# A change to a kernel

A Trainium2 kernel in raw Bass. Each change is traced through the code before it is run; then its result is given, and at the end why.

## The inputs

From the reference program:

~~~python
D_MODEL = 1024
BATCH = 1
SEQ = 256
DEPTH = 1
D_MIX = D_MODEL
D_MLSTM = D_MIX // 2
D_DIFF = D_MIX - D_MLSTM
ML_HEADS = 4
ML_HD = D_MLSTM // ML_HEADS
CONV_W = 4
CHUNK = 128
DA_HEADS = 4
DA_VD = D_DIFF // DA_HEADS
DA_QD = DA_VD // 2
Q_BLOCK = 128
REL_BUCKETS = 32
REL_MAX_DIST = 128
N_GROUPS = 4
EXP_PER_GROUP = 8
N_EXPERTS = N_GROUPS * EXP_PER_GROUP
TOP_K_FINE = 2
D_FF_EXP = 512
EPS = 1e-6
SUBLN_EPS = 1e-5
IN_COLS = 3 * D_MLSTM + 3 * D_DIFF
DEPTH_2 = 2
SSD_D_INNER = D_MODEL
SSD_HEADDIM = 64
SSD_HEADS = SSD_D_INNER // SSD_HEADDIM
SSD_GROUPS = 2
SSD_HPG = SSD_HEADS // SSD_GROUPS
SSD_STATE = 128
SSD_CONV = 4
SSD_CHUNK = 128
SSD_CONV_DIM = SSD_D_INNER + 2 * SSD_GROUPS * SSD_STATE
RET_HEADS = 4
RET_QK_DIM = 128
RET_HEAD_V = D_MODEL // RET_HEADS
RET_CHUNK = 128
ROPE_BASE = 10000.0
ATT_Q_HEADS = 16
ATT_KV_HEADS = 2
ATT_GROUP = ATT_Q_HEADS // ATT_KV_HEADS
ATT_HEAD_DIM = D_MODEL // ATT_Q_HEADS
WINDOW = 128
ATT_BLOCK = 128
N_BRANCH = 3
D_FF = 2816
def setup_inputs(seed=0):
    out = dict(first_inputs(seed))
    for name, value in second_inputs(seed + 1).items():
        if name != "x":
            out[name + "_2"] = value
    return out
def setup_inputs(seed=0):
    import zlib
    import numpy as np
    out = dict(_drawn_inputs(seed))
    spreads = {}
    factors = {'b_rg': 2.87, 'attn_sinks_2': 6.082}
    for name, (base, spread) in spreads.items():
        noise = np.random.default_rng([zlib.crc32(name.encode()), seed]).standard_normal(out[name].shape)
        drawn = base * np.exp(spread * noise) if base else spread * noise
        out[name] = __import__('jax').numpy.asarray(drawn.astype(out[name].dtype))
    for name, factor in factors.items():
        out[name] = (out[name] * factor).astype(out[name].dtype)
    return out
~~~

## The kernel

This version passes the check below. Parts that the changes do not touch are left out, as marked.

~~~python
from contextlib import ExitStack, contextmanager
import math
import concourse.bass as bass
import numpy as np
from concourse import mybir
P = 128
T = 256
TT = T // P
D = 1024
KT = D // P
UNIT = 2048
SLOTS = 6
# ... lines 13 to 21 left out
QUAD = 4
QUADS = EXPERTS // QUAD
LAM_INIT = 0.8 - 0.6 * math.exp(-0.3 * 0)
EPS = 1e-6
# ... lines 26 to 31 left out
CONV_T = 12
RET_H = 4
ATT_H = 16
ATT_D = 64
# ... lines 36 to 52 left out
FIRST = [("g2", KT), ("convw", 16), ("convb", 4), ("mnorm", 4), ("mskip", 4), ("wgate", 12 * GATE_ROWS),
         ("bi", 1), ("bf", 1), ("lam", 256), ("danorm", 1), ("wroute", KT * 36), ("broute", 36),
# ... lines 55 to 59 left out
    out, at = {}, 0
# ... lines 61 to 64 left out
def place(jobs, banks):
    where, uses = {}, [0] * banks
    for i, name in enumerate(jobs):
        if name is None:
            continue
# ... lines 70 to 74 left out
FIRST_JOBS = ([f"n1.{i}" for i in range(4)]
# ... lines 76 to 78 left out
              + ["kd.1", "gcol", "bc.0", "bc.1"]
# ... lines 80 to 84 left out
              + [f"n2.{i}" for i in range(4)] + ["route", "rank"])
PROJECTIONS = [f"{s}.{i}" for s in ("c", "v", "qd", "kd", "vd", "z") for i in range(2)]
OUT_SPLIT = [f"out.{n}.{u}" for u in range(2) for n in range(2)]
FIRST_SPLIT = PROJECTIONS[1:] + OUT_SPLIT
# ... lines 89 to 99 stand in the diff
            ("d_var", 1), ("ym", 1), ("y_lo", 1), ("unit_lo", 1), ("dn", 1), ("ym", 1), ("y_lo", 1), ("unit_lo", 1), ("y_lo", 1), ("unit_lo", 1),
# ... lines 101 to 107 stand in the diff
def with_skips(jobs):
    return [n for job in jobs for n in ([None, job] if job in [f"f1.in.{i}.a" for i in SKIPPED] else [job])]
LAYER_JOBS = ([f"f1.n.{i}" for i in range(4)] + with_skips(ffn_in_jobs("f1"))
              + [f"f1.out.{n}.{t}" for n in range(2) for t in range(2)]
# ... lines 112 to 171 left out
    def bank(self, job):
        return self.where[job][0]
    def count(self, job, extra):
        b, use = self.where[job]
        n = self.base[b] + use + extra
        return n if self.l is None else self.l * self.uses[b] + n
    def full(self, job):
        return self.full_sems[self.bank(job)]
    def free(self, job):
        return self.free_sems[self.bank(job)]
    def filled(self, job):
        return self.full(job), self.count(job, 1)
    def drained(self, job):
        return self.free(job), self.count(job, 1)
    def claim(self, pe, job):
        b, use = self.where[job]
        if self.base[b] + use:
            pe.wait_ge(self.free(job), self.count(job, 0))
    def claimed_after(self, job, held):
        (b, use), (of, held_use) = self.where[job], self.where[held]
# ... lines 192 to 194 left out
class Units:
    def __init__(self, landed_sems, parts_sem, units, slots, base, parts_base, B, l=None):
        self.landed_sems, self.parts_sem, self.base, self.B, self.l = landed_sems, parts_sem, base, B, l
# ... lines 198 to 210 left out
    def landed(self, name):
# ... lines 212 to 227 left out
class Flags:
    def __init__(self, make, prefix, per, l=None, before={}):
        self.make, self.prefix, self.per, self.l, self.before = make, prefix, per, l, before
        self.sems, self.raised, self.asked = {}, {}, {}
    def sem(self, name):
        if name not in self.sems:
            self.sems[name] = self.make(f"{self.prefix}{name}")
        return self.sems[name]
    def __getitem__(self, name):
        self.raised[name] = self.raised.get(name, 0) + 1
        return self.sem(name)
    def at(self, name, k=1):
        self.asked[name] = max(k, self.asked.get(name, 0))
        n = k + self.before.get(name, 0)
        assert n > 0, name
        return self.sem(name), (n if self.l is None else self.l * self.per.get(name, 1) + n)
# ... lines 244 to 248 left out
class Progress:
# ... lines 250 to 256 left out
    def sem(self, name):
        if name not in self.loads:
            self.loads[name] = self.make(name)
        return self.loads[name]
    def __getitem__(self, name):
        engine = self.where[name][0]
        self.raised[engine].append(name)
        return self.sems[engine]
    def at(self, name, k=1):
        engine, counts = self.where[name]
        return self.sems[engine], counts[k - 1]
    def settle(self):
        for engine, names in self.flat.items():
            assert self.raised[engine] == names, (engine, self.raised[engine])
class Chain:
    def __init__(self, engine, sem, base=0, per=0, l=None):
        self.engine, self.sem, self.base, self.per, self.l, self.n = engine, sem, base, per, l, 0
    def __call__(self, ins):
        self.n += 1
        n = self.base + self.n
        ins.then_inc(self.sem, 1)
        self.engine.wait_ge(self.sem, n if self.l is None else self.l * self.per + n)
def bc(ap, shape):
    while len(ap.shape) < len(shape):
        ap = ap.unsqueeze(len(ap.shape))
    return ap.to_broadcast(shape)
def split(ap, n):
    return ap.rearrange("p (n b) -> p n b", n=n)
class Memory:
    def __init__(self, area):
        self.area, self.at, self.high = area, 0, 0
    def take(self, n):
        ap = self.area[:, self.at:self.at + n]
# ... lines 290 to 297 stand in the diff
    pool.tensor_tensor(out, out, minus_half, ALU.pow).then_inc(flag, 1)
def inverse_root(pool, step, out, sums, minus_half, width, eps, flag):
    step(pool.tensor_scalar(out, sums, 1.0 / width, eps, ALU.mult, ALU.add))
    pool.tensor_tensor(out, out, minus_half, ALU.pow).then_inc(flag, 1)
def turn_rows(pe, B, names, ps, src, ident, F, f):
    for job in names:
        B.claim(pe, job)
    for t in range(TT):
        pe.wait_ge(*F.at(f"{f}.xn", t + 1))
        for i, job in enumerate(names):
# ... lines 308 to 329 stand in the diff
def project_columns(pe, B, U, ps, ring, job, unit, moving, ready=None):
    B.claim(pe, job)
    pe.wait_ge(*U.landed(unit))
    w = ring[U.slot(unit)].rearrange("p (k n) -> p k n", k=KT)
    for c in range(2):
        for k in range(KT):
            if ready and c == 0:
                pe.wait_ge(*ready[k])
            mm = pe.matmul(ps[B.bank(job)][:, c * T:(c + 1) * T], w[:, k, c * P:(c + 1) * P], moving[:, k, :],
                           start=k == 0, stop=k == KT - 1)
    mm.then_inc(B.full(job), 1)
def project_rows(pe, B, U, ps, ring, jobs, units, held):
    for u, unit in enumerate(units):
        pe.wait_ge(*U.landed(unit))
        w = ring[U.slot(unit)].rearrange("p (k n) -> p k n", k=KT // 2)
        for t in range(TT):
            if u == 0:
                B.claim(pe, jobs[t])
            for k in range(KT // 2):
                kk = u * (KT // 2) + k
                mm = pe.matmul(ps[B.bank(jobs[t])][:], held[:, kk, t * P:(t + 1) * P], w[:, k, :],
                               start=kk == 0, stop=kk == KT - 1)
# ... lines 352 to 355 left out
def expert_load(sp, m, landed, experts, u, quad):
    block = [u in units for units in BLOCKS].index(True)
    at = BLOCKS[block].index(u) * UNIT
    sp.dma_start(m.expert_slots[slot_of(u)], experts[quad, block, :, at:at + UNIT]).then_inc(landed[landing(u)], 16)
def load_units(sp, U, ring, source, ring_read=None, after_first=None, wait_too=None):
    for i, name in enumerate(U.names):
        if wait_too:
            wait_too(i)
        before = U.before(i)
        if before is not None:
            sp.wait_ge(*U.given_back(U.names[before]))
        elif U.l is not None:
            name_before = U.names[U.last(U.slots[i])]
            sp.wait_ge(*(U.given_back_by_layer_before(name_before) if U.ends[name_before] is None else ring_read))
        sp.dma_start(ring[U.slots[i]], source(i)).then_inc(U.landed_sems[U.slots[i]], 16)
# ... lines 371 to 378 stand in the diff
        earlier = [n for n in FIRST_SPLIT[:FIRST_SPLIT.index(name)] if HIGH_HOME[n] == home]
        if earlier:
            act.wait_ge(*U.given_back(earlier[-1]))
        act.wait_ge(*U.landed(name))
        act.activation(m.high[home], m.ring[U.slot(name)], ACT.Copy).then_inc(F["unit_hi"], 1)
    def evict(job, dst):
        act.wait_ge(*B.filled(job))
        act.activation(dst, split(ps[B.bank(job)][:], 2) if len(dst.shape) == 3 else ps[B.bank(job)][:],
                       ACT.Copy).then_inc(B.free(job), 1)
# ... lines 388 to 394 stand in the diff
    first_unit("v.0")
    act.wait_ge(*F.at("lam_dots", 2))
    act.activation(m.lam[:, 2:4], m.lam[:, 0:2], ACT.Exp).then_inc(F["lam_exp"], 1)
    first_unit("v.1")
# ... lines 399 to 401 left out
    act.wait_ge(*F.at("conv", 4))
    act.activation(m.cv, m.cv, ACT.Silu).then_inc(F["cact"], 1)
# ... lines 404 to 412 left out
    step(act.activation(m.frow[1][0:4, :], m.frow[1][0:4, :], ACT.Exp, scale=-1.0))
# ... lines 414 to 421 left out
    act.activation(m.em, m.gcol[:, 8:16], ACT.Exp, scale=-1.0).then_inc(F["em"], 1)
    for h in range(H1):
        act.wait_ge(*B.drained(f"bc.{h // 2}"))
# ... lines 425 to 442 left out
    def gate(i):
        job = f"z.{i}"
        act.wait_ge(*B.filled(job))
        act.activation(m.ez[:, 2 * i:2 * i + 2, :], split(ps[B.bank(job)][:], 2), ACT.Tanh, scale=0.5).then_inc(B.free(job), 1)
    def whole(c, scale):
        act.activation(m.yhi_first_r[:, c, :], m.yT[:, c, :], ACT.Copy, scale=scale).then_inc(F["y_hi"], 1)
# ... lines 449 to 456 left out
    whole(slice(0, 2), 0.5)
    gate(1)
    act.wait_ge(*F.at("ym", 2))
    whole(slice(2, 4), 0.5)
# ... lines 461 to 463 left out
    whole(slice(4, 8), 1.0)
# ... lines 465 to 469 left out
    act.activation(m.junk, m.x[:, 0, :], ACT.Square, scale=D ** -0.5, accum_out=m.ss[:, 0:1]).then_inc(F["n2.ss"], 1)
# ... lines 471 to 473 left out
    act.wait_ge(*F.at("n2.ss"))
    act.activation(m.junk, m.x[:, 1, :], ACT.Square, scale=D ** -0.5, accum_out=m.ss[:, 1:2]).then_inc(F["n2.ss"], 1)
# ... lines 476 to 481 left out
def raw_columns(copy, eng, B, ps, m, F, odd, t, flag):
    for i in range(odd, 4, 2):
        job = f"n2.{i}"
        eng.wait_ge(*(F.at("xturned", i + 1) if t == 0 else B.filled(job)))
        dst, bank = m.hT[:, 2 * i:2 * i + 2, t * P:(t + 1) * P], half_of(ps, B, job, t)
        ins = copy(dst, bank, ACT.Copy) if odd else copy(dst, bank)
# ... lines 488 to 497 stand in the diff
    inverse_root(pool, step, m.dv, m.dv, m.half[:, 0:8], P, SUBLN_EPS, F["d_rstd"])
    for t in range(TT):
        pool.wait_ge(*F.at("n2.ss", t + 1))
        root_of_mean_of(pool, step, m, m.ss, t, F["n2.rstd"])
# ... lines 502 to 509 stand in the diff
        slot = U.slot(name)
        dve.wait_ge(*F.at("unit_hi", FIRST_SPLIT.index(name) + 1))
        dve.tensor_tensor(m.ring_r[slot], m.ring[slot], m.high[HIGH_HOME[name]].bitcast(F32),
# ... lines 513 to 519 stand in the diff
    first_unit("c.1")
    dve.wait_ge(F.sem("params"), 16)
    for i in range(2):
        dve.tensor_tensor_reduce(m.lamj[:, i * 64:(i + 1) * 64], p["lam"][:, i * 128:i * 128 + 64],
                                 p["lam"][:, i * 128 + 64:i * 128 + 128], 1.0, 0.0, ALU.mult, ALU.add,
                                 m.lam[:, i:i + 1]).then_inc(F["lam_dots"], 1)
    wroute = p["wroute"].rearrange("p (k n) -> p k n", k=KT)
    dve.tensor_tensor(wroute, wroute, bc(p["g2"], [P, KT, 36]), ALU.mult).then_inc(F["wroute"], 1)
    for i in range(2):
# ... lines 529 to 532 left out
        dve.wait_ge(*F.at("pad"))
        for h in (2 * i, 2 * i + 1):
            causal_conv(dve, step, m.cv[:, h, :], m.cpad[:, h, :], p["convw"][:, 4 * h:4 * h + 4],
                        p["convb"][:, h:h + 1], F["conv"])
# ... lines 537 to 548 left out
    dve.wait_ge(*F.at("cact"))
    for h in range(H1):
        dve.tensor_scalar(m.cv[:, h, :], m.cv[:, h, :], p["mskip"][:, h:h + 1], None, ALU.mult).then_inc(F["skip"], 1)
    dve.wait_ge(*F.at("lam_exp"))
# ... lines 553 to 567 left out
        job = f"bc.{i}"
        dve.wait_ge(*B.filled(job))
        spread_and_mask(dve, split(ps[B.bank(job)][:], 2), m.me[:, 2 * i:2 * i + 2, :], m.c["mask"], B.free(job))
    scale = 64 ** -0.5
# ... lines 572 to 574 left out
        job = f"ds0.{c}"
# ... lines 576 to 581 left out
    for hp in range(2):
        for c in range(2):
            job = f"ds1.{hp}.{c}"
            dve.wait_ge(*B.filled(job))
            dst = m.dp[1][:, c, 2 * hp:2 * hp + 2, :]
# ... lines 587 to 591 left out
            dve.tensor_reduce(m.dmax[:, n:n + 2], dst, AX.X, ALU.max, negate=True).then_inc(F["ds_max"], 1)
# ... lines 593 to 616 left out
    for t in range(TT):
        job = f"num.{t}"
        dve.wait_ge(*B.filled(job))
        dve.tensor_tensor(m.hm[:, 4 * t:4 * t + 4, :], split(ps[B.bank(job)][:], 4),
                          bc(m.den[:, 4 * t:4 * t + 4], [P, 4, P]), ALU.mult).then_inc(B.free(job), 1)
# ... lines 622 to 624 left out
        job = f"daT.{i}"
# ... lines 626 to 633 left out
        job = f"hT.{i}"
# ... lines 635 to 661 left out
    dve.tensor_tensor(m.ydh, m.ydh, bc(m.dv, [P, 8, P]), ALU.mult).then_inc(F["dn"], 1)
# ... lines 663 to 665 left out
        job = f"ydT.{i}"
# ... lines 667 to 682 left out
    def normal_rows(t):
        for n in range(2):
            dve.wait_ge(*B.drained(f"out.{n}.{t}"))
        dve.wait_ge(*F.at("n2.rstd", t + 1))
        dve.tensor_scalar(m.xn[:, t, :], m.x[:, t, :], m.ss[:, t:t + 1], None, ALU.mult).then_inc(F["n2.xn"], 1)
    normal_rows(0)
    dve.wait_ge(*F.at("n2.rstd", 2))
# ... lines 690 to 692 left out
def causal_conv(dve, step, out, padded, w, b, flag):
    step(dve.tensor_scalar(out, padded[:, 0:T], w[:, 0:1], b, ALU.mult, ALU.add))
    for j in range(1, 4):
        ins = dve.scalar_tensor_tensor(out=out, in0=padded[:, j:j + T], scalar=w[:, j:j + 1], in1=out,
                                       op0=ALU.mult, op1=ALU.add)
        if j < 3:
            step(ins)
    ins.then_inc(flag, 1)
def later_taps(dve, step, out, padded, w, flag):
    for j in range(1, 4):
        ins = dve.scalar_tensor_tensor(out=out, in0=padded[:, j:j + T], scalar=w[:, j:j + 1], in1=out,
                                       op0=ALU.mult, op1=ALU.add)
        if j < 3:
            step(ins)
    ins.then_inc(flag, 1)
def spread_and_mask(dve, bank, out, mask, flag):
    both = mask.unsqueeze(1).to_broadcast([P, 2, P])
    dve.tensor_tensor(out[:, :, 0:P], bank[:, :, 0:P], both, ALU.add)
    dve.tensor_copy(out[:, :, P:T], bank[:, :, P:T])
    dve.tensor_tensor(out[:, :, T:T + P], bank[:, :, P:T], both, ALU.add).then_inc(flag, 1)
def centre(dve, step, x, stat, width, flag):
    step(dve.tensor_reduce(stat, x, AX.X, ALU.add, negate=True))
    step(dve.tensor_scalar(stat, stat, 1.0 / width, None, ALU.mult))
    dve.tensor_tensor(x, x, bc(stat, list(x.shape)), ALU.add).then_inc(flag, 1)
def first_tensor(pe, m, ps, B, U, F):
    ident = m.c["ident"]
    ring = m.ring
    pe.wait_ge(F.sem("const_in"), 16)
    turn_rows(pe, B, [f"n1.{i}" for i in range(4)], ps, m.xn, ident, F, "n1")
    def first_unit(name, k):
        pe.wait_ge(*F.at("unit_lo", FIRST_SPLIT.index(name) + 1))
# ... lines 724 to 727 left out
    def turn_tokens(name, src):
        for i in range(2):
            pe.wait_ge(*B.drained(f"{src}.{i}"))
        for t in range(TT):
            job = f"{name}.{t}"
            B.claim(pe, job)
            for h in range(H1):
                mm = pe.transpose(ps[B.bank(job)][:, h * P:(h + 1) * P], m.cols[src][:, h, t * P:(t + 1) * P], ident)
            mm.then_inc(B.full(job), 1)
    def turn_heads(name, src, ready):
        pe.wait_ge(*F.at(ready))
        for i in range(2):
            job = f"{name}.{i}"
            B.claim(pe, job)
            for k in range(2):
                for t in range(TT):
# ... lines 744 to 751 stand in the diff
    pe.wait_ge(F.sem("params"), 16)
    pe.wait_ge(*F.at("cact"))
    for name, w in (("mq", m.p["wmq"]), ("mk", m.p["wmk"])):
        for i in range(2):
# ... lines 756 to 769 left out
    for k in range(12):
        src = m.cols[("mq", "mk", "v")[k // 4]]
        mm = pe.matmul(ps[B.bank("gates")][0:GATE_ROWS, 0:T], wgate[:, k, :], src[:, k % 4, :], start=k == 0, stop=k == 11)
# ... lines 773 to 778 left out
    for half, row in enumerate((m.frow[0], m.frow[5])):
        for t in range(TT):
            o = half * 8 + t * 4
            mm = pe.transpose(ps[B.bank("gcol")][:, o:o + 4], row[0:4, t * P:(t + 1) * P], ident[0:4, 0:4])
    mm.then_inc(B.full("gcol"), 1)
    for i in range(2):
        spread_rows(pe, B, ps, f"bc.{i}", m.frow[4], ident, 4, 2 * i)
# ... lines 786 to 791 left out
    for h in range(H1):
        for c in range(2):
            half = slice(c * 64, c * 64 + 64)
# ... lines 795 to 798 left out
    for hp in range(2):
        for c in range(2):
            B.claim(pe, f"ds1.{hp}.{c}")
        for k in range(2):
            for c in range(2):
                job, half, h = f"ds1.{hp}.{c}", slice(c * 64, c * 64 + 64), 2 * hp + k
# ... lines 805 to 817 left out
        job = f"num.{t}"
# ... lines 819 to 833 left out
    for i in range(3):
        job = f"daT.{i}"
        B.claim(pe, job)
        pe.wait_ge(*F.at("da", 1 if i == 0 else 2))
        for k in range(4):
            src = m.dp[0][:, 0, k, :] if i == 0 else m.dp[1][:, 0, 2 * (i - 1) + k // 2, (k % 2) * P:(k % 2 + 1) * P]
# ... lines 840 to 848 left out
        job = f"dout.{t}"
# ... lines 850 to 866 left out
    def out_part(n, t, u, ks):
        parts = first_unit(f"out.{n}.{u}", KT // 2)
        for k in ks:
            kk = u * (KT // 2) + k
# ... lines 871 to 873 left out
    for half in range(2):
# ... lines 875 to 894 left out
    wroute = m.p["wroute"].rearrange("p (k n) -> p k n", k=KT)
# ... lines 896 to 916 left out
    bank = ps[B.bank(job)]
# ... lines 918 to 922 left out
        mm = pe.matmul(ps[B.bank(job)][:, k * T:(k + 1) * T], ident[0:n, first + k:first + k + 1].to_broadcast([n, P]),
                       rows[0:n, :], start=True, stop=True)
# ... lines 925 to 932 left out
    bank, chosen, before, ones = ps[B.bank("rank")], m.r.chosen, m.c["before"], m.c["ones"][:, 0:P]
# ... lines 934 to 949 left out
        ins = dve.scalar_tensor_tensor(out=r.lg[:, t, :], in0=ps[B.bank("route")][:, t * 36:(t + 1) * 36],
                                       scalar=m.ss[:, t:t + 1], in1=m.p["broute"], op0=ALU.mult, op1=ALU.add)
# ... lines 952 to 956 left out
    full = [P, TT, GROUPS, PER_GROUP]
# ... lines 958 to 963 left out
    step(dve.scalar_tensor_tensor(out=r.le, in0=r.hot1, scalar=NEG, in1=r.le, op0=ALU.mult, op1=ALU.add))
# ... lines 965 to 974 left out
    bank = ps[B.bank("rank")]
    step(dve.scalar_tensor_tensor(out=r.rank, in0=bank[:, 0:64].rearrange("p (t e) -> p t e", t=TT), scalar=1.0,
                                  in1=r.chosen, op0=ALU.add, op1=ALU.mult))
# ... lines 978 to 981 left out
        ins = dve.tensor_tensor(r.ranks[:, t, EXPERTS:PASSES * EXPERTS].rearrange("p (q e) -> p q e", q=PASSES - 1),
                                r.rank[:, t, :].unsqueeze(1).to_broadcast([P, PASSES - 1, EXPERTS]),
                                bc(m.c["first"][:, 1:], [P, PASSES - 1, EXPERTS]), ALU.subtract)
# ... lines 985 to 1005 left out
        ins = dve.tensor_copy(r.gates[:, t, EXPERTS:].rearrange("p (q e) -> p q e", q=PASSES - 1),
                              r.gates[:, t, 0:EXPERTS].unsqueeze(1).to_broadcast([P, PASSES - 1, EXPERTS]))
# ... lines 1008 to 1037 left out
def moe_select(dve, m, out, turn):
    at = turn * QUAD
    cols = m.r.ranks[:, :, bass.ds(at, QUAD)]
    o = out.rearrange("p t (e s) -> p t e s", e=QUAD)
    for t in range(TT):
        ins = dve.tensor_tensor(o[:, t], m.c["slot"].rearrange("p (e s) -> p e s", e=QUAD),
                                bc(cols[:, t, :], [P, QUAD, CAP]), ALU.is_equal)
# ... lines 1045 to 1098 left out
def moe_gather(pe, m, ps, M):
    for g in range(2):
        for k in range(4):
            kk = 4 * g + k
# ... lines 1103 to 1106 left out
def moe_tensor(pe, m, ps, F, M, landed):
    ident = m.c["ident"]
# ... lines 1109 to 1119 left out
    with pe.Fori(0, turns) as i:
        pe.wait_ge(M["hidden"], since(i))
        for first, bank in ((0, GATE), (UP_UNIT, UP)):
# ... lines 1123 to 1144 left out
        def sums(n):
# ... lines 1146 to 1220 left out
def unit_hi(act, m, U, F, names, j, his):
# ... lines 1222 to 1225 left out
def unit_lo(dve, m, U, F, f, names, j, his):
# ... lines 1227 to 1233 left out
def split_columns(pe, B, ps, job, parts, moving, ready=None):
    for c in range(2):
        mm = column_half(pe, B, ps, job, parts, moving, c, ready)
    mm.then_inc(B.full(job), 1)
def column_half(pe, B, ps, job, parts, moving, c, ready=None):
# ... lines 1239 to 1248 left out
    for c, job in enumerate(jobs):
        B.claim(pe, job)
        bank = ps[B.bank(job)]
# ... lines 1252 to 1258 left out
def whole_half(pe, B, U, ps, m, job, unit, t, ready=None, between=None):
# ... lines 1260 to 1283 left out
        job = f"{f}.n.{i}"
# ... lines 1285 to 1290 left out
def turned(B, F, f, i, t):
    return F.at("turned", TURNED_BEFORE[f] + i + 1) if t == 0 else B.filled(f"{f}.n.{i}")
def half_of(ps, B, job, t):
    return split(ps[B.bank(job)][:], 2)[:, :, t * P:(t + 1) * P]
# ... lines 1295 to 1311 left out
        job = f"{f}.out.{n}.{t}"
# ... lines 1313 to 1323 left out
        for kk in (2 * i, 2 * i + 1):
# ... lines 1325 to 1368 left out
def ffn_columns_scalar(act, m, ps, B, F, f, gain, t):
    for i in (1, 3):
        job = f"{f}.n.{i}"
        act.wait_ge(*turned(B, F, f, i, t))
        bank = half_of(ps, B, job, t)
        for k in range(2):
            kk = 2 * i + k
            ins = act.activation(m.hfull[:, kk, t * P:(t + 1) * P], bank[:, k, :], ACT.Copy, scale=gain[:, kk:kk + 1])
        ins.then_inc(F["whole_act"] if t == 0 else B.free(job), 1)
def ffn_parts_scalar(act, m, B, F, f):
    for t in range(TT):
        tokens = slice(t * P, (t + 1) * P)
# ... lines 1381 to 1392 left out
        job = f"{f}.out.{n}.{t}"
# ... lines 1394 to 1402 left out
def ffn_vector(dve, step, m, ps, B, U, F, f, gain, post, next_unit, next_columns, post_landed=None):
# ... lines 1404 to 1437 left out
        job, c = f"{f}.n.{i}", slice(2 * i, 2 * i + 2)
# ... lines 1439 to 1441 left out
def ffn_parts_vector(dve, m, F, f):
    for t in range(TT):
        tokens = slice(t * P, (t + 1) * P)
# ... lines 1445 to 1452 left out
        job = f"{f}.out.{n}.{t}"
# ... lines 1454 to 1468 left out
def root_of_mean_of(pool, step, m, out, t, flag):
    step(pool.tensor_tensor(out[:, t:t + 1], out[:, t:t + 1], m.c["eps"][:, 0:1], ALU.add))
    pool.tensor_tensor(out[:, t:t + 1], out[:, t:t + 1], m.half[:, 0:1], ALU.pow).then_inc(flag, 1)
# ... lines 1472 to 1492 left out
def mix_tensor(pe, m, ps, B, U, F):
    ident, ring = m.c["ident"], m.ring
    moving = [x.rearrange("p t k n -> p k t n") for x in (m.mh_r, m.mhlo_r)]
    def part_rows(job, parts, u, t, held, ready=None, between=None):
        for k in range(KT // 2):
            kk = u * (KT // 2) + k
# ... lines 1499 to 1547 left out
        job = f"xbc.{i}"
# ... lines 1549 to 1568 left out
    def mid_columns(job, held, ready=None):
# ... lines 1570 to 1581 left out
    for half, row in enumerate((m.drow[0], m.drow[1])):
# ... lines 1583 to 1591 left out
        job = f"xst.{i}"
# ... lines 1593 to 1624 left out
        job = f"sy.{i}"
# ... lines 1626 to 1654 left out
        job = f"rT.{i}"
# ... lines 1656 to 1664 left out
        mm = pe.transpose(ps[B.bank("avT")][:, t * P:(t + 1) * P], m.akv[:, T + t * P:T + (t + 1) * P], ident)
# ... lines 1666 to 1668 left out
    def scores(t, groups):
        per, keys = (4, P) if t == 0 else (2, T)
        for g in groups:
            for kv in range(2):
                B.claim(pe, f"as.{t}.{kv}.{g}")
            for k in range(per):
                for kv in range(2):
                    job, half = f"as.{t}.{kv}.{g}", slice(kv * 64, kv * 64 + 64)
# ... lines 1677 to 1703 left out
        job = f"{name}.{b}.{i}"
# ... lines 1705 to 1745 left out
def mix_columns_scalar(act, m, ps, B, F, t):
    for i in range(4):
        act.wait_ge(*turned(B, F, "mx", i, t))
        bank = half_of(ps, B, f"mx.n.{i}", t)
        for k in range(2):
            kk = 2 * i + k
            ins = act.activation(m.mh_r[:, t, kk, :], bank[:, k, :], ACT.Copy, scale=m.lp["gmix"][:, kk:kk + 1])
        ins.then_inc(F["mx.hi"], 1)
def mix_scalar(act, step, m, ps, B, U, F, next_unit, next_columns):
# ... lines 1755 to 1779 left out
    for i in range(6):
        job = f"xbc.{i}"
# ... lines 1782 to 1789 left out
        for n in (2 * i, 2 * i + 1):
            ins = act.activation(m.xc[:, n, :], m.xpad[:, n, 0:T], ACT.Identity, bias=lp["convb"][:, n:n + 1],
                                 scale=lp["convw"][:, 4 * n:4 * n + 1])
# ... lines 1793 to 1809 left out
        job = f"z.{i}"
# ... lines 1811 to 1816 left out
        job = f"cb.{g}"
# ... lines 1818 to 1831 left out
    act.activation(m.omean, m.ov, ACT.Copy, scale=-1.0 / T).then_inc(F["o_mean"], 1)
    step(act.activation(m.oshift, m.ov, ACT.Copy, scale=-T ** -1.5))
    for n in range(TT * RET_H):
        ins = act.activation(m.osqh[:, n, :], m.roh[:, n, :], ACT.Square, scale=T ** -0.5, bias=m.oshift[:, n:n + 1],
                             accum_out=m.ov[:, n:n + 1])
# ... lines 1837 to 1845 left out
    def queries(i):
        job = f"aq.{i}"
        act.wait_ge(*B.filled(job))
        act.activation(m.aq[:, 2 * i:2 * i + 2, :], split(ps[B.bank(job)][:], 2), ACT.Copy,
                       scale=ATT_D ** -0.5).then_inc(B.free(job), 1)
# ... lines 1851 to 1859 left out
        ins = act.activation(m.rgh[:, n, :], m.rgh[:, n, :], ACT.Copy, scale=m.ov[:, n:n + 1])
# ... lines 1861 to 1873 left out
        job = f"g.{b}.{i}"
# ... lines 1875 to 1886 left out
    for i in range(4):
        job = f"rT.{i}"
        act.wait_ge(*B.filled(job))
        for k in range(2):
            n = 2 * i + k
            ins = act.activation(m.yret[:, n, :], ps[B.bank(job)][:, k * T:(k + 1) * T], ACT.Copy,
                                 scale=lp["gret"][:, n:n + 1])
# ... lines 1894 to 1899 left out
        ins = act.activation(m.yhi_r[1][:, k, :], m.zT[:, k, :], ACT.Copy, scale=lp["gssd"][:, k:k + 1])
# ... lines 1901 to 1923 left out
    act.activation(m.srs, m.srs, ACT.Exp, scale=-0.5).then_inc(F["ssd_rs"], 1)
# ... lines 1925 to 1960 left out
    at = 2 * ((i + 2) % 4)
    return m.sg[:, at:at + 2, :]
def turned_probs(eng, m, ps, B, F, t, kv, j, s):
    job = f"ap.0.{kv}.{j}" if t == 0 else f"ap.1.{kv}.{j}.{s}"
# ... lines 1965 to 1969 left out
    dst = m.pT[:, n * 512:(n + 1) * 512]
# ... lines 1971 to 1977 left out
def mix_columns_vector(dve, step, m, ps, B, F, t):
    for i in range(4):
        job = f"mx.n.{i}"
        dve.wait_ge(*F.at("mx.hi", 4 * t + i + 1))
        bank = half_of(ps, B, job, t)
        for k in range(2):
            kk = 2 * i + k
# ... lines 1985 to 2042 left out
    for at in (32, 64, 96):
# ... lines 2044 to 2249 left out
def lay_out(sb, both):
# ... lines 2251 to 2264 left out
    with both(F32) as sb_f32:
        m.xn = split(sb_f32("rows", TT * D), TT)
        hT, ring, area = sb_f32("columns", KT * T), sb_f32("ring", SLOTS * UNIT), sb_f32("work", total)
# ... lines 2268 to 2285 left out
    W = Memory(area)
# ... lines 2287 to 2360 left out
    W = Memory(area)
# ... lines 2362 to 2369 left out
    W = Memory(area)
# ... lines 2371 to 2392 left out
    conv = W.take(CONV_T * (T + 3) + CONV_T * T)
# ... lines 2394 to 2406 left out
    turned = W.take(KT * T)
# ... lines 2408 to 2417 left out
def build(nc, x, const, first, second, layer, post, post2, normf, w_first, w_experts, w_layers, out):
    with ExitStack() as ctx:
        def sb(name, shape, dt):
            return ctx.enter_context(nc.sbuf_tensor(name, shape, dt))
        def sem(name):
            return ctx.enter_context(nc.semaphore(name))
# ... lines 2424 to 2429 left out
        full = [sem(f"bank{b}_full") for b in range(BANKS)]
        free = [sem(f"bank{b}_read") for b in range(BANKS)]
        landed = [sem(f"slot{s}_landed") for s in range(SLOTS)]
        parts = sem("unit_parts_read")
        F = Progress(sem, FIRST_ORDER)
        B1 = Banks(full, free, FIRST_JOBS, [0] * BANKS)
        U1 = Units(landed, parts, FIRST_UNITS, FIRST_SLOTS, [0] * SLOTS, LAYER_PARTS, B1)
        M = {n: sem(f"moe_{n}") for n in ("sel", "selg", "gathered", "columns", "used", "gate_silu", "dve_step", "hidden",
                                          "turned", "selgT", "hid_turned", "hidT", "rows", "summed", "added")}
        gained = sem("gained_rows")
        flags = {}
        first_layer = Flags(lambda n: flags[n] if n in flags else flags.setdefault(n, sem(n)), "b_", {})
        steps = {n: sem(f"{n}_step") for n in ("pool", "act", "dve")}
        layer_loads, table_loads, post_loads, post2_loads = [sem(n) for n in ("layer_loads", "table_loads", "post_loads",
                                                                              "post2_loads")]
        experts_landed = [sem(f"expert_slot{u}_landed") for u in range(EXPERT_SLOTS)]
        def layer_parts(l):
            B = Banks(full, free, LAYER_JOBS, B1.after(), l)
            U = Units(landed, parts, LAYER_UNITS, LAYER_SLOTS, *U1.after(), B, l)
            G = Flags(lambda n: flags[n] if n in flags else flags.setdefault(n, sem(n)), "b_", LAYER_PER, l, LAYER_BEFORE)
            return B, U, G
        raised = [{} for _ in range(LAYERS)]
        def close(G):
            for n, k in G.raised.items():
                raised[G.l][n] = raised[G.l].get(n, 0) + k
# ... lines 2455 to 2461 stand in the diff
                    expert_load(sp, m, experts_landed, w_experts, first_in(slot), 0)
            load_units(sp, U1, m.ring, lambda i: w_first[i],
                       after_first={2: lambda: sp.dma_start(m.first_area, first).then_inc(F.sem("params"), 16),
                                    SLOTS - 1: fill_free})
            turns = moe_loads(sp, m, B1, U1, F, M, experts_landed, w_experts)
            sp.wait_ge(M["used"], turns * LOADS + 2)
            sp.sem_inc(F.sem("const_in"), 1)
            def last_experts(i):
                if i == min(SECOND_IN.values()):
                    sp.wait_ge(M["used"], turns * LOADS + max(SECOND_IN) + 1)
            for l in range(LAYERS):
                B, U, G = layer_parts(l)
                load_units(sp, U, m.ring, lambda i: w_layers[l, i], G.at("f2.pss", 0), None, last_experts if l == 0 else None)
# ... lines 2475 to 2482 stand in the diff
            first_pool(pool, first, m, B1, F)
            pool.wait_ge(*F.at("passes"))
            pool.dma_start(m.normf, normf.to_broadcast([P, D])).then_inc(table_loads, 16)
            pool.dma_start(m.layer_area, layer[0]).then_inc(layer_loads, 16)
            for t in range(TT):
                root, mean = m.ss[:, t:t + 1], m.pr[:, t:t + 1]
                pool.wait_ge(*first_layer.at("f2.pss", t + 1))
                root_of_mean_of(pool, first, m, m.ss, t, first_layer["f2.prstd"])
                pool.wait_ge(*first_layer.at("f2.prstd", t + 1))
                pool.wait_ge(*first_layer.at("f2.ss", t + 1))
                for _ in range(2):
                    first(pool.tensor_tensor(mean, mean, root, ALU.mult))
                root_of_mean_of(pool, first, m, m.pr, t, first_layer["f2.rstd"])
# ... lines 2496 to 2512 left out
        def _(act):
# ... lines 2514 to 2517 left out
            for t in range(TT):
                act.wait_ge(M["added"], turns * 4 + 2 + t)
                act.activation(m.spare[t], m.x[:, t, :], ACT.Square, scale=D ** -0.5,
                               accum_out=m.ss[:, t:t + 1]).then_inc(first_layer["f2.pss"], 1)
                act.wait_ge(*first_layer.at("f2.pss", t + 1))
                act.wait_ge(gained, t + 1)
                act.activation(m.spare[t], m.xn[:, t, :], ACT.Square, scale=D ** -0.5,
                               accum_out=m.pr[:, t:t + 1]).then_inc(first_layer["f2.ss"], 1)
# ... lines 2526 to 2550 left out
        def _(dve):
# ... lines 2552 to 2556 left out
            for t in range(TT):
                dve.wait_ge(M["added"], turns * 4 + 2 + t)
                dve.tensor_tensor(m.xn[:, t, :], m.x[:, t, :], m.normf, ALU.mult).then_inc(gained, 1)
# ... lines 2560 to 2567 left out
            for t in range(TT):
                dve.wait_ge(gained, t + 1)
                dve.wait_ge(*first_layer.at("f2.prstd", t + 1))
                dve.tensor_scalar(m.x[:, t, :], m.xn[:, t, :], m.ss[:, t:t + 1], None, ALU.mult).then_inc(first_layer["f2.x"], 1)
                dve.wait_ge(*first_layer.at("f2.x", t + 1))
                dve.wait_ge(*first_layer.at("f2.rstd", t + 1))
                dve.tensor_scalar(m.xn[:, t, :], m.x[:, t, :], m.pr[:, t:t + 1], None,
                                  ALU.mult).then_inc(first_layer["f2.xn"], 1)
# ... lines 2576 to 2618 left out
def cols(v):
# ... lines 2620 to 2641 left out
def kernel(**inputs):
# ... lines 2643 to 2647 left out
    ident = np.eye(P, dtype=np.float32)
# ... lines 2649 to 2732 left out
~~~

## The check

Each version is built for the chip and then run in the instruction-level simulator with its race detector on. The run must end, and the outputs must be finite and agree with the reference within bounds. A version can fail by a data race, a semaphore race, a deadlock, NaN or inf, wrong values, a read of memory that it has not written, or a refusal by the build. The simulator fills memory that was never written with NaN and refuses most reads of bytes that still belong to an earlier tile.

## Change 1, to the kernel above

~~~diff
--- before.py
+++ after.py
@@ -89,11 +89,11 @@
 FIRST_UNITS = ([(name, name) for name in PROJECTIONS] + [(name, name if name.endswith(".1") else None) for name in OUT_SPLIT])
 HIGH_HOME = dict(zip(FIRST_SPLIT, "MDLMDLMLMPLMPRM"))
 FIRST_ORDER = {
-    "act": [("n1.ss", 2), ("x_hi", 1), ("unit_hi", 2), ("lam_exp", 1), ("unit_hi", 3), ("cact", 1),
+    "act": [("n1.ss", 2), ("n1.cols_act", 2), ("x_hi", 1), ("unit_hi", 2), ("lam_exp", 1), ("unit_hi", 3), ("cact", 1),
             ("unit_hi", 2), ("softplus", 1), ("unit_hi", 2), ("em", 1), ("me", 8), ("ds_exp", 16),
             ("unit_hi", 3), ("h_sq", 1), ("d_sq", 1), ("unit_hi", 1), ("y_hi", 2),
             ("unit_hi", 1), ("y_hi", 1), ("unit_hi", 1), ("n2.ss", 1), ("xcols_act", 2), ("n2.ss", 1), ("lg_exp", 2), ("le_exp", 1)],
-    "dve": [("pad", 1), ("n1.xn", 2), ("x_lo", 1), ("unit_lo", 1), ("lam_dots", 2), ("wroute", 1), ("unit_lo", 1), ("conv", 2),
+    "dve": [("pad", 1), ("n1.xn", 2), ("n1.cols", 2), ("x_lo", 1), ("unit_lo", 1), ("lam_dots", 2), ("wroute", 1), ("unit_lo", 1), ("conv", 2),
             ("unit_lo", 1), ("conv", 2), ("unit_lo", 4),
             ("irow", 1), ("absf", 1), ("minf", 1), ("skip", 4), ("rows", 2), ("unit_lo", 1),
             ("ds_max", 6), ("unit_lo", 1), ("da", 2), ("unit_lo", 2), ("h_centred", 1), ("h_var", 1), ("hn", 1), ("unit_lo", 1),
@@ -101,7 +101,7 @@
             ("xcols", 2), ("n2.xn", 1),
             ("lg_max", 1), ("chosen", 1), ("n2.xn", 1), ("le_diff", 1), ("passes", 1)],
     "pool": [("n1.rstd", 2), ("h_rstd", 1), ("d_rstd", 1), ("n2.rstd", 2)],
-    "pe": [("xturned", 4)]}
+    "pe": [("n1.turned", 4), ("xturned", 4)]}
 def ffn_in_jobs(f):
     return [f"{f}.in.{i}" for i in range(WHOLE_UNITS)] + [f"{f}.in.{i}.{n}" for i in range(WHOLE_UNITS, FT) for n in "ab"]
 SKIPPED = range(4, 18, 2)
@@ -290,8 +290,9 @@
         self.at += n
         self.high = max(self.high, self.at)
         return ap
-def square_sums(act, x, scratch, sums, flag):
-    for t in range(TT):
+def square_sums(act, x, scratch, sums, landed, flag):
+    for t in range(TT):
+        act.wait_ge(landed[t], 16)
         act.activation(scratch[:, t, :], x[:, t, :], ACT.Square, scale=D ** -0.5, accum_out=sums[:, t:t + 1]).then_inc(flag(), 1)
 def root_of_mean(pool, step, out, eps, minus_half, flag):
     step(pool.tensor_tensor(out, out, eps, ALU.add))
@@ -308,22 +309,23 @@
             for k in range(2):
                 mm = pe.transpose(ps[B.bank(job)][:, k * T + t * P:k * T + t * P + P],
                                   src[:, t, (2 * i + k) * P:(2 * i + k + 1) * P], ident)
-            if t == TT - 1:
-                mm.then_inc(B.full(job), 1)
-def take_columns(eng, B, names, ps, dst, gain, odd):
-    for i, job in enumerate(names):
-        if i % 2 != odd:
-            continue
-        eng.wait_ge(*B.filled(job))
-        bank = split(ps[B.bank(job)][:], 2)
-        if not odd:
-            eng.tensor_tensor(dst[:, 2 * i:2 * i + 2, :], bank, bc(gain[:, 2 * i:2 * i + 2], [P, 2, T]),
-                              ALU.mult).then_inc(B.free(job), 1)
-        else:
-            for k in range(2):
-                ins = eng.activation(dst[:, 2 * i + k, :], bank[:, k, :], ACT.Copy,
-                                     scale=gain[:, 2 * i + k:2 * i + k + 1])
-            ins.then_inc(B.free(job), 1)
+            mm.then_inc(F[f"{f}.turned"] if t == 0 else B.full(job), 1)
+def take_columns(eng, B, F, f, names, ps, dst, gain, odd, flag):
+    for t in range(TT):
+        tokens = slice(t * P, (t + 1) * P)
+        for i, job in enumerate(names):
+            if i % 2 != odd:
+                continue
+            eng.wait_ge(*(F.at(f"{f}.turned", i + 1) if t == 0 else B.filled(job)))
+            bank = half_of(ps, B, job, t)
+            if not odd:
+                ins = eng.tensor_tensor(dst[:, 2 * i:2 * i + 2, tokens], bank, bc(gain[:, 2 * i:2 * i + 2], [P, 2, P]),
+                                        ALU.mult)
+            else:
+                for k in range(2):
+                    ins = eng.activation(dst[:, 2 * i + k, tokens], bank[:, k, :], ACT.Copy,
+                                         scale=gain[:, 2 * i + k:2 * i + k + 1])
+            ins.then_inc(F[flag] if t == 0 else B.free(job), 1)
 def wait_columns(pe, B, names):
     for job in names:
         pe.wait_ge(*B.drained(job))
@@ -371,8 +373,7 @@
         if after_first is not None and i in after_first:
             after_first[i]()
 def first_scalar(act, step, m, ps, B, U, F):
-    act.wait_ge(F.sem("x_in"), 16)
-    square_sums(act, m.x, m.xn, m.ss, lambda: F["n1.ss"])
+    square_sums(act, m.x, m.xn, m.ss, [F.sem(f"x_in{t}") for t in range(TT)], lambda: F["n1.ss"])
     act.wait_ge(F.sem("const_in"), 16)
     def first_unit(name):
         home = HIGH_HOME[name]
@@ -388,7 +389,7 @@
     def columns(name, i):
         evict(f"{name}.{i}", m.cols[name][:, 2 * i:2 * i + 2, :])
     n1 = [f"n1.{i}" for i in range(4)]
-    take_columns(act, B, n1, ps, m.xT, m.c["g1"], 1)
+    take_columns(act, B, F, "n1", n1, ps, m.xT, m.c["g1"], 1, "n1.cols_act")
     wait_columns(act, B, n1)
     act.activation(m.hT_r, m.xT, ACT.Copy).then_inc(F["x_hi"], 1)
     first_unit("c.1")
@@ -488,10 +489,10 @@
         ins.then_inc(F[flag] if flag else B.free(job), 1)
 def first_pool(pool, step, m, B, F):
     step(pool.memset(m.half, -0.5))
+    for t in range(TT):
+        pool.wait_ge(*F.at("n1.ss", t + 1))
+        inverse_root(pool, step, m.ss[:, t:t + 1], m.ss[:, t:t + 1], m.half[:, 0:1], 1, EPS, F["n1.rstd"])
     pool.wait_ge(F.sem("const_in"), 16)
-    for t in range(TT):
-        pool.wait_ge(*F.at("n1.ss", t + 1))
-        root_of_mean_of(pool, step, m, m.ss, t, F["n1.rstd"])
     pool.wait_ge(*F.at("h_var"))
     inverse_root(pool, step, m.hv, m.hv, m.half[:, 0:8], P, EPS, F["h_rstd"])
     pool.wait_ge(*F.at("d_var"))
@@ -502,8 +503,8 @@
 def first_vector(dve, step, m, ps, B, U, F, M):
     p = m.p
     dve.memset(m.cpad[:, :, 0:3], 0.0).then_inc(F["pad"], 1)
-    dve.wait_ge(F.sem("x_in"), 16)
-    for t in range(TT):
+    for t in range(TT):
+        dve.wait_ge(F.sem(f"x_in{t}"), 16)
         dve.wait_ge(*F.at("n1.rstd", t + 1))
         dve.tensor_scalar(m.xn[:, t, :], m.x[:, t, :], m.ss[:, t:t + 1], None, ALU.mult).then_inc(F["n1.xn"], 1)
     def first_unit(name):
@@ -513,7 +514,7 @@
                           ALU.subtract).then_inc(F["unit_lo"], 1)
     dve.wait_ge(F.sem("const_in"), 16)
     n1 = [f"n1.{i}" for i in range(4)]
-    take_columns(dve, B, n1, ps, m.xT, m.c["g1"], 0)
+    take_columns(dve, B, F, "n1", n1, ps, m.xT, m.c["g1"], 0, "n1.cols")
     wait_columns(dve, B, n1)
     dve.wait_ge(*F.at("x_hi"))
     dve.tensor_tensor(m.xlo_first_r, m.xT, m.hT_r.bitcast(F32), ALU.subtract).then_inc(F["x_lo"], 1)
@@ -744,8 +745,7 @@
                     mm = pe.transpose(ps[B.bank(job)][:, k * T + t * P:k * T + t * P + P],
                                       src[:, t * 4 + 2 * i + k, :], ident)
             mm.then_inc(B.full(job), 1)
-    wait_columns(pe, B, [f"n1.{i}" for i in range(4)])
-    project_columns(pe, B, U, ps, ring, "c.0", "c.0", m.xT)
+    project_columns(pe, B, U, ps, ring, "c.0", "c.0", m.xT, [B.drained(f"n1.{k // 2}") for k in range(KT)])
     pe.wait_ge(*F.at("x_lo"))
     for job in ("c.1", "v.0", "v.1", "qd.0"):
         project(job)
@@ -2455,7 +2455,8 @@
         block = ctx.enter_context(nc.Block())
         @block.sync
         def _(sp):
-            sp.dma_start(m.x, x.rearrange("b (t p) d -> p (b t) d", p=P)).then_inc(F.sem("x_in"), 16)
+            for t in range(TT):
+                sp.dma_start(m.x[:, t, :], x[0, t * P:(t + 1) * P, :]).then_inc(F.sem(f"x_in{t}"), 16)
             sp.dma_start(m.const[:], const).then_inc(F.sem("const_in"), 16)
             def fill_free():
                 for slot in (18, 19):
@@ -2475,8 +2476,8 @@
                 close(G)
             G = layer_parts(LAYERS - 1)[2]
             sp.wait_ge(*G.at("f2.x", 2))
-            sp.dma_start(out.rearrange("b (t p) d -> p (b t) d", p=P), m.x).then_inc(F.sem("x_in"), 16)
-            sp.wait_ge(F.sem("x_in"), 32)
+            sp.dma_start(out.rearrange("b (t p) d -> p (b t) d", p=P), m.x).then_inc(F.sem("out_written"), 16)
+            sp.wait_ge(F.sem("out_written"), 16)
         @block.gpsimd
         def _(pool):
             first = Chain(pool, steps["pool"])
~~~

### Trace

1. The hunks, in order.
- `FIRST_ORDER`: adds `n1.cols_act` (2, act), `n1.cols` (2, dve) and `n1.turned` (4, pe).
- `square_sums`: waits on `landed[t]` per token tile.
- `turn_rows`: the last transpose of each job increments `n1.turned` at t=0 and `B.full(job)` at t=1.
- `take_columns`: split by token tile. At t=0 it waits on `n1.turned` and raises a flag; at t=1 it waits on `B.filled` and raises `B.free`. It reads the PSUM banks of `n1.0` to `n1.3` and writes `m.xT`.
- `first_scalar`, `first_vector`: per-tile semaphores `x_in0`, `x_in1`, and the new `take_columns` arguments.
- `first_pool`: `inverse_root` with width 1 and `EPS` replaces `root_of_mean_of`, moved above the `const_in` wait.
- `first_tensor`: `wait_columns` is removed; `project_columns` gets a `ready` list.
- Sync: the x load becomes two DMAs; the final store uses `out_written`.

2. Do the progress counts match? `turn_rows` raises `n1.turned` once per job at t=0, four times, before any `xturned`. ACT takes i=1,3 at t=0 and raises `n1.cols_act` twice, after two `n1.ss` and before `x_hi`. DVE takes i=0,2 and raises `n1.cols` twice, after two `n1.xn` and before `x_lo`. These agree with the table, so `settle` finds the same lists. `B.full` and `B.free` are still raised once per job.

3. Are the split loads waited for? Each DMA moves `[128, 1024]` into `m.x[:, t, :]` and has its own semaphore, incremented by 16. ACT waits with `act.wait_ge(landed[t], 16)` and DVE with `dve.wait_ge(F.sem(f"x_in{t}"), 16)`, each before its read of tile t. The store is followed by `sp.wait_ge(F.sem("out_written"), 16)` on a fresh semaphore. Three names replace one, two more semaphores; the total cannot be formed from the printed lines.

4. Does the Pool step need the constants? `inverse_root` reads `m.ss[:, t:t + 1]`, written by the ACT accumulator and guarded by `F.at("n1.ss", t + 1)`, and `m.half`, set by `step(pool.memset(m.half, -0.5))`. `EPS` is an immediate, so `m.c["eps"]` is no longer read. The value is `(ss * 1.0 + 1e-6) ** -0.5`, the same formula. All operands are in SBUF, legal for GpSimd. The later `const_in` wait stays in place for the `n2` roots.

5. The layout of an `n1` bank. The transpose writes `ps[B.bank(job)][:, k * T + t * P:k * T + t * P + P]`. With T=256 and P=128:
- t=0: columns 0–127 (k=0) and 256–383 (k=1).
- t=1: columns 128–255 and 384–511.
All 512 fp32 columns are one 2 KiB bank, on all 128 partitions. `half_of(ps, B, job, 0)` reads columns 0–127 and 256–383. The indices are right and the two halves are disjoint in bytes, yet they share bank and quadrants.

6. PE by hand. It claims four banks, waits for `n1.xn` 1, and issues eight transposes. `n1.turned` rises to its 1st, 2nd, 3rd and 4th count after jobs 0, 1, 2, 3. It then executes `pe.wait_ge(*F.at(f"{f}.xn", t + 1))` for t=1 and issues eight more transposes into the same four banks. That wait is the only one between the two rounds; nothing in `turn_rows` asks for `n1.cols` or `n1.cols_act`.

7. DVE by hand. It issues both `n1.xn` instructions first, then waits for `const_in`, then enters `take_columns`. At t=0, i=0 it waits only for `F.at("n1.turned", 1)` and reads the bank of `n1.0`; at i=2 it waits for count 3 and reads the bank of `n1.2`. Is this read kept apart from PE's t=1 writes into those banks? PE is released by `n1.xn` 2, which DVE raises just ahead of the reads. PE's first t=1 transpose targets the bank of `n1.0`, the very bank that DVE reads next. The read does not wait for `B.filled("n1.0")`, and the write does not wait for `n1.cols`. Neither side orders the other.

8. ACT by hand. After the two squares and the `const_in` wait, it waits for `n1.turned` counts 2 and 4 and copies out of the banks of `n1.1` and `n1.3`. Its reads are tied to PE's t=0 writes alone. PE's t=1 writes hang on `n1.xn` 2, which descends from `n1.rstd` 2 and `n1.ss` 2; both squares precede ACT's PSUM reads, so that chain says nothing about them. The copies may finish early on one schedule, but no semaphore makes it so.

9. Is a disjoint column range enough? The Trainium skill, page "PSUM — Partial Sum Buffer", states that two engines on one bank and quadrant at once raise `PSUM_COLLISION`, even when they touch disjoint columns, and that colliding readers mostly get wrong data. Its rule is to guard by bank and quadrant, not by address. The old `take_columns` obeyed this by reading only after `B.filled(job)`, when both rounds were written. The new t=0 reads break it in all four banks.

10. The passing code has a similar shape in `raw_columns` (`xturned`) and `turned`. The PE lines that pair with those readers are left out, so their ordering cannot be traced. For `n1` the PE loop is printed whole and carries no wait on the t=0 readers. The flags `n1.cols` and `n1.cols_act` are raised and never asked for in the printed lines.

11. The t=1 reads wait for `B.filled(job)`, raised by the last transpose into that bank; these are ordered. `B.free(job)` sits on the last t=1 instruction of each job. The same PSUM page states that the ScalarE and VectorE queues are strict FIFO, so the t=0 instructions of that engine were issued earlier. Completion of the `n1.cols` flags is not awaited by name. The t=0 and t=1 writes to `m.xT` cover different token columns.

12. The removed `wait_columns(pe, ...)`. At c=0, k=0..7 PE waits for `B.drained` of `n1.0, n1.0, n1.1, n1.1, n1.2, n1.2, n1.3, n1.3` before reading `moving[:, k, :]`. Row k of `m.xT` comes from job k // 2, so each read has its guard. The bank of `c.0` is in its first use, so `B.claim` adds no wait. No cycle appears: the drains depend only on `turn_rows`, which lies earlier in PE's stream.

13. Weighing. Counts, DMA waits, Pool arithmetic and the `ready` list close on printed lines, so neither a refusal nor a deadlock is expected. The open fault is the pair of step 7: DVE's t=0 read of the bank of `n1.0` against PE's t=1 transpose into the same bank, with ACT's reads of `n1.1` and `n1.3` as further cases. The missing order is structural and lies at the start of the run, ahead of any wrong value it could cause. The doubt is that the bytes are disjoint, and a byte-level comparison would not flag them. The forecast is a PSUM bank conflict reported as a data race.

Verdict before the run: it fails with a data race (chance of passing: 42 in 100).

### Result

The version failed with a data race.

~~~text
PsumBankConflict: PSUM bank conflict (core 0): PE WRITE(bank0) and the earlier DVE READ(bank0) both use PSUM bank 0, partitions 0-31, and nothing orders them: the earlier instruction is DVE instruction #4 and engine PE is only synchronized with DVE instructions through #3.
Prior Instruction I-3318 : DVE TensorTensor wait:S[first_pe]>=1 out=[dt.float32@work_set+26683:[[33064, 128], [256, 2], [1, 128]]] in=[dt.float32@bank0_set:[[512, 128], [256, 2], [1, 128]], dt.float32@const_set+796:[[804, 128], [1, 2], [0, 128]]] op=AluOpType.mult  update:S[first_dve]++1
Current Instruction I-6343 :  PE Matmult wait:S[first_dve]>=3 out=[dt.float32@bank0_set+128:[[512, 128], [1, 128]]] in=[dt.float32@const_set:[[804, 128], [1, 128]], dt.float32@rows_set+1024:[[2048, 128], [1, 128]]] start_tensor_calc=True stop_tensor_calc=True is_transpose=True tile_size=(128, 128) tile_position=(0, 0) 
~~~

## Trying a fix

Steps 6 and 7 found this: I-6343, the first t=1 transpose into bank0, waits only for `S[first_dve]>=3`, which is `n1.xn` 2, while I-3318, the t=0 read raising count 4, is still free to run. A repair can hold each t=1 transpose behind its bank's reader, ACT's included.

~~~diff
--- before.py
+++ after.py
@@ -307,4 +307,6 @@
         pe.wait_ge(*F.at(f"{f}.xn", t + 1))
         for i, job in enumerate(names):
+            if t:
+                pe.wait_ge(*F.at(f"{f}.cols_act" if i % 2 else f"{f}.cols", i // 2 + 1))
             for k in range(2):
                 mm = pe.transpose(ps[B.bank(job)][:, k * T + t * P:k * T + t * P + P],
~~~

Before its t=1 transposes PE now waits for `n1.cols` 1, `n1.cols_act` 1, `n1.cols` 2 and `n1.cols_act` 2, for jobs 0 to 3 in turn. Each matches the t=0 reader of that bank, and `B.full` then carries the order on. The readers need only `n1.turned`, the constants and earlier work, so no cycle forms. No flag or semaphore is added. The risk is a fault further on that the first one hid, such as an overlap in left-out layout lines. Chance of passing: 90 in 100.

The patched version passed the check.

The run confirms that the four waits close the reported conflict and that the rest of change 1 passes with them; it was not run on a chip. The patch cures the fault: a t=1 transpose starts only after the t=0 reader of its bank has finished. It gives up the overlap of that read with that write and keeps the per-tile flow. The `n1.cols_act` waits were not tested apart from the `n1.cols` waits.

## Why change 1 failed

The deciding rule comes from the Trainium skill, page "PSUM — Partial Sum Buffer": two engines that use one bank and quadrant must be ordered, even on disjoint columns. Before the change every reader of the four `n1` banks in `take_columns` waited for `B.filled(job)`, raised by the last t=1 transpose of the job, so no TensorE write followed a read within one job. By that page overlapping accesses on a chip raise `PSUM_COLLISION`, and colliding reads mostly return wrong data.

The trace in hindsight. Step 7 decided it by naming the reported pair, and step 9 supplied the rule. The result settles the doubt of step 13: the detector flags a shared bank although the columns are disjoint. The ACT reads of step 8 were not reported, but the printed lines left them without an order in the same way, and the patched version orders them too. It does so with the flags that step 10 saw raised and never asked for. The patched version keeps the split loads, the Pool change and the `ready` list of steps 3, 4 and 12.

To carry over. When a change lets ScalarE or VectorE read part of a PSUM bank before TensorE has finished filling it, check for a semaphore between that read and every later TensorE write into the same bank and quadrant. Disjoint columns do not protect the pair; separate banks, separate quadrants or an order through semaphores do. The rule holds for any two of TensorE, ScalarE and VectorE, two reads included.
